# A change to a kernel

A Trainium2 kernel in Tile. Each change is traced through the code before it is run; then its result is given, and at the end why.

## The inputs

From the reference program:

~~~python
D_MODEL = 1024
BATCH = 1
SEQ = 128
DEPTH = 1
DEC_BATCH = 1
DEC_SEQ = 2048
PAST_LEN = 128
GRID_W = 64
N_MIXERS = 2
HGRN_EXPAND = 128
HGRN_HEADS = D_MODEL // HGRN_EXPAND
HGRN_DK = HGRN_EXPAND
HGRN_DV = D_MODEL // HGRN_HEADS
CHUNK = 32
N_HGRN = (DEPTH + N_MIXERS - 1) // N_MIXERS
N_CONV = DEPTH // N_MIXERS
CONV_W = 3
D_FF = 2816
N_MOD = 6
EPS = 1e-6
kernel_name = "hybrid_hgrn2_shortconv_dit_step"
_drawn_inputs = setup_inputs
def setup_inputs(seed: int = 0) -> dict:
    key = jax.random.key(seed)
    ks = jax.random.split(key, 22)
    hk = HGRN_HEADS * HGRN_DK
    hv = HGRN_HEADS * HGRN_DV
    def nrm(k, shape, scale):
        return jax.random.normal(k, shape, jnp.float32) * scale
    return {
        "x_prompt": nrm(ks[0], (BATCH, SEQ, D_MODEL), 1.0),
        "x_sample": nrm(ks[1], (DEC_BATCH, DEC_SEQ, D_MODEL), 1.0),
        "state_hgrn": nrm(ks[2], (DEC_BATCH, N_HGRN, 2, HGRN_HEADS, HGRN_DK, HGRN_DV), 0.5),
        "c": nrm(ks[3], (DEC_BATCH, D_MODEL), 1.0),
        "c_ctx": nrm(ks[4], (D_MODEL,), 1.0),
        "ada_w": nrm(ks[5], (DEPTH, D_MODEL, N_MOD * D_MODEL), 0.5 * D_MODEL ** -0.5),
        "ada_b": nrm(ks[6], (DEPTH, N_MOD * D_MODEL), 0.02),
        "norm_mix_w": 1.0 + nrm(ks[7], (DEPTH, D_MODEL), 0.05),
        "norm_ffn_w": 1.0 + nrm(ks[8], (DEPTH, D_MODEL), 0.05),
        "hgrn_w_in": nrm(ks[9], (N_HGRN, D_MODEL, 3 * hk + 2 * hv), D_MODEL ** -0.5),
        "hgrn_lower_bounds": nrm(ks[10], (2, N_HGRN + 1, hk), 0.1),
        "hgrn_gnorm_w": 1.0 + nrm(ks[11], (N_HGRN, HGRN_DV), 0.05),
        "hgrn_w_out": nrm(ks[12], (N_HGRN, hv, D_MODEL), hv ** -0.5),
        "sconv_w_in": nrm(ks[13], (N_CONV, D_MODEL, 3 * D_MODEL), D_MODEL ** -0.5),
        "sconv_conv_w": nrm(ks[14], (N_CONV, CONV_W, D_MODEL), CONV_W ** -0.5),
        "sconv_conv_b": nrm(ks[15], (N_CONV, D_MODEL), 0.01),
        "sconv_w_out": nrm(ks[16], (N_CONV, D_MODEL, D_MODEL), D_MODEL ** -0.5),
        "ffn_w_up": nrm(ks[17], (DEPTH, D_MODEL, 2 * D_FF), D_MODEL ** -0.5),
        "ffn_conv_w": nrm(ks[18], (DEPTH, CONV_W, D_FF), CONV_W ** -0.5),
        "ffn_conv_b": nrm(ks[19], (DEPTH, D_FF), 0.01),
        "ffn_w_down": nrm(ks[20], (DEPTH, D_FF, D_MODEL), D_FF ** -0.5),
        "final_norm_w": 1.0 + nrm(ks[21], (D_MODEL,), 0.05),
    }
def setup_inputs(seed=0):
    import zlib
    import numpy as np
    out = dict(_drawn_inputs(seed))
    spreads = {}
    factors = {'state_hgrn': 8.0, 'norm_ffn_w': 4.145, 'hgrn_gnorm_w': 5.545, 'ffn_conv_b': 26.512}
    for name, (base, spread) in spreads.items():
        noise = np.random.default_rng([zlib.crc32(name.encode()), seed]).standard_normal(out[name].shape)
        drawn = base * np.exp(spread * noise) if base else spread * noise
        out[name] = __import__('jax').numpy.asarray(drawn.astype(out[name].dtype))
    for name, factor in factors.items():
        out[name] = (out[name] * factor).astype(out[name].dtype)
    return out
~~~

## The kernel

This version passes the check below.

~~~python
from contextlib import ExitStack
import concourse.bass as bass
import concourse.tile as tile
from concourse import mybir
from concourse.masks import make_identity
from concourse._compat import with_exitstack
F32 = mybir.dt.float32
F16 = mybir.dt.float16
U32 = mybir.dt.uint32
AF = mybir.ActivationFunctionType
ALU = mybir.AluOpType
PSUM = bass.MemoryType.PSUM
DRAM = bass.MemoryType.DRAM
P = 128
D = 1024
KT = D // P
HEADS = 8
NLAT = 2048
NCTX = 128
NTOK = NLAT + NCTX
NCB = 22
ROW = 64
EPS = 1e-6
WS = 64.0
IWS = 1.0 / WS
PIECES = [(0, 512), (512, 512), (1024, 512), (1536, 512), (2048, 128)]
CTX = 4
PV_ADAB = 0
PV_NM = 48
PV_NF = 56
PV_FW = 64
PV_LB = 72
PV_GN = 104
PV_CW = 105
PV_CB = 171
PV_N = 193
@with_exitstack
def backbone_kernel(
    ctx: ExitStack,
    tc: tile.TileContext,
    xT: bass.AP,
    adaT: bass.AP,
    cc: bass.AP,
    pvec: bass.AP,
    w_in: bass.AP,
    w_out: bass.AP,
    w_up: bass.AP,
    w_down: bass.AP,
    state: bass.AP,
    yT: bass.AP,
    st_out: bass.AP,
):
    nc = tc.nc
    V = nc.vector
    A = nc.scalar
    T = nc.tensor
    G = nc.gpsimd
    sb = ctx.enter_context(tc.tile_pool(name="sb", bufs=1))
    ps = ctx.enter_context(tc.tile_pool(name="ps", bufs=4, space=PSUM))
    dr = ctx.enter_context(tc.tile_pool(name="dr", bufs=1, space=DRAM))
    uid = [0]
    def tl(shape, dt, tag, bufs=1):
        uid[0] += 1
        return sb.tile(shape, dt, tag=tag, name=f"{tag}_{uid[0]}", bufs=bufs)
    def pt(shape, tag, dt=F32):
        uid[0] += 1
        return ps.tile(shape, dt, tag=tag, name=f"{tag}_{uid[0]}", bufs=4)
    BUFS = {
        "q": 2, "f": 2, "k": 1, "W": 1, "V": 1, "R": 1, "qh": 1, "kh": 1,
        "qi": 1, "ks": 1, "kT": 1, "v": 2, "Am": 1, "SF": 2, "SB": 1,
        "og": 1, "o16": 1, "oT": 1, "qx": 1, "kx": 1,
        "op": 5, "qb": 5, "kvb": 5, "sg": 5,
    }
    def rt(shape, dt, tag):
        return tl(shape, dt, tag, BUFS[tag])
    EV = ["W", "V", "R", "k", "qh", "kh", "Am", "kT"]
    OD = ["q", "q", "f", "f", "v", "v", "qi", "ks"]
    LV = ["op", "qb", "kvb", "sg"]
    I32 = tl([P, P], F32, "I32")
    make_identity(nc, I32)
    I16 = tl([P, P], F16, "I16")
    V.tensor_copy(I16, I32)
    ones = tl([P, P], F32, "ones")
    G.memset(ones, 1.0)
    mh = tl([P, 4], F32, "mh")
    G.memset(mh, -0.5)
    m32 = tl([P, 512], F32, "m32")
    G.memset(m32, 0.0)
    G.memset(m32.rearrange("p (b c) -> p b c", c=32)[:, :, 0:1], 1.0)
    mk = tl([P, 2, 64], F32, "mk")
    G.memset(mk, 1.0)
    for hf in range(2):
        sl = slice(64 * hf, 64 * hf + 64)
        G.affine_select(out=mk[sl, 0], in_=mk[sl, 0], compare_op=ALU.is_ge, fill=0.0,
                        base=0, pattern=[[1, 64]], channel_multiplier=-1)
        G.affine_select(out=mk[sl, 1], in_=mk[sl, 1], compare_op=ALU.is_ge, fill=0.0,
                        base=0, pattern=[[-1, 64]], channel_multiplier=1)
    mku = mk.bitcast(U32)
    sel = []
    for i in range(1):
        t = tl([P, 2, 4, 64], F32, f"sel{i}")
        G.memset(t, 0.0)
        sel.append(t)
    pv = tl([P, PV_N], F32, "pv")
    nc.sync.dma_start(pv, pvec)
    cs = tl([P, 2, D], F32, "cs")
    for s in range(2):
        nc.sync.dma_start(cs[:, s], cc[s : s + 1, :].partition_broadcast(P))
    lbx = tl([P, 2, 2, 8], F32, "lbx")
    lbv = pv[:, PV_LB : PV_LB + 32].rearrange("p (d i h) -> p d i h", d=2, i=2)
    lbm = tl([P, 2, 8], F32, "lbm")
    V.tensor_tensor(lbm, lbv[:, :, 0], lbv[:, :, 1], ALU.max)
    for i in range(2):
        V.tensor_tensor(lbx[:, :, i], lbv[:, :, i], lbm, ALU.subtract)
    A.activation(lbx, lbx, AF.Exp)
    V.tensor_tensor(lbm, lbx[:, :, 0], lbx[:, :, 1], ALU.add)
    V.reciprocal(lbm, lbm)
    V.tensor_tensor(lbm, lbm, lbx[:, :, 0], ALU.mult)
    c0 = tl([P, 2, 8], F32, "c0")
    c1 = tl([P, 2, 8], F32, "c1")
    c1n = tl([P, 2, 8], F32, "c1n")
    V.tensor_scalar(c0, lbm, 0.5, 0.5, ALU.mult, ALU.add)
    V.tensor_scalar(c1, lbm, -0.5, 0.5, ALU.mult, ALU.add)
    V.tensor_scalar(c1n, lbm, 0.5, -0.5, ALU.mult, ALU.add)
    A.activation(cs, cs, AF.Silu)
    gw64 = tl([P, 1], F32, "gw64")
    V.tensor_scalar_mul(gw64, pv[:, PV_GN : PV_GN + 1], WS)
    cws = tl([P, 66], F32, "cws")
    V.tensor_scalar_mul(cws, pv[:, PV_CW : PV_CW + 66], IWS)
    mod = tl([P, 48, 2], F32, "mod")
    def ada(j0, j1):
        for j in range(j0, j1):
            raw = tl([P, D], F32, "wr", 2)
            nc.sync.dma_start(raw, adaT[j * P : (j + 1) * P, :])
            for s in range(2):
                junk = rt([P, D], F16, "og")
                V.scalar_tensor_tensor(junk, raw, 1.0, cs[:, s], ALU.mult, ALU.mult,
                                       accum_out=mod[:, j, s : s + 1])
        V.tensor_tensor(
            mod[:, j0:j1], mod[:, j0:j1],
            pv[:, PV_ADAB + j0 : PV_ADAB + j1].unsqueeze(2).to_broadcast([P, j1 - j0, 2]),
            ALU.add)
    wmod = tl([P, 2, 8, 2], F32, "wmod")
    def norm_scale(i, col, chunk):
        V.scalar_tensor_tensor(
            wmod[:, i], mod[:, 8 * chunk : 8 * chunk + 8], 1.0,
            pv[:, col : col + 8].unsqueeze(2).to_broadcast([P, 8, 2]), ALU.add, ALU.mult)
    def rstd_bc(sq_acc, n):
        nb = n // P
        pss = pt([P, 4], "sc")
        for j in range(nb):
            T.matmul(pss[:, j : j + 1], sq_acc[:, j * P : (j + 1) * P], ones[:, 0:1],
                     start=True, stop=True)
        r = tl([P, 4], F32, "rs", 2)
        V.tensor_scalar(r[:, :nb], pss[:, :nb], 1.0 / D, EPS, ALU.mult, ALU.add)
        r2 = tl([P, 4], F32, "rs2", 2)
        G.tensor_tensor(r2[:, :nb], r[:, :nb], mh[:, :nb], ALU.pow)
        bc = pt([P, 512], "sc")
        for j in range(nb):
            dg = tl([P, P], F32, "dg", 2)
            V.tensor_scalar_mul(dg, I32, r2[:, j : j + 1])
            T.matmul(bc[:, j * P : (j + 1) * P], ones, dg, start=True, stop=True)
        return bc
    def sumsq(xs, n, tags):
        acc = rt([P, 512], F32, tags[2])
        A.activation(acc[:, :n], xs[0][:, :n], AF.Square)
        for k in range(1, KT):
            sq = rt([P, 512], F32, tags[k % 2])
            A.activation(sq[:, :n], xs[k][:, :n], AF.Square)
            V.tensor_tensor(acc[:, :n], acc[:, :n], sq[:, :n], ALU.add)
        return acc
    def modulated(xs, bc, n, i, chunk, s, alloc, ttag):
        hs = []
        for k in range(KT):
            t = rt([P, 512], F32, ttag)
            V.scalar_tensor_tensor(t[:, :n], xs[k][:, :n], wmod[:, i, k, s : s + 1],
                                   bc[:, :n], ALU.mult, ALU.mult)
            h = alloc(k)
            sh = mod[:, 8 * chunk + k, s : s + 1]
            A.activation(h[:, 0, :], t[:, :n], AF.Identity, bias=sh)
            V.scalar_tensor_tensor(h[:, 1, :], t[:, :n], sh, h[:, 0, :], ALU.add, ALU.subtract)
            hs.append(h)
        return hs
    def load_w(src, dsthi, dstlo, scale=WS):
        raw = tl([P, D], F32, "wr", 2)
        nc.sync.dma_start(raw, src)
        r3 = raw.rearrange("p (k c) -> p k c", c=P)
        if isinstance(scale, float):
            A.activation(dsthi, r3, AF.Copy, scale=scale)
        else:
            A.activation(dsthi, r3, AF.Identity, scale=scale)
        V.scalar_tensor_tensor(dstlo, r3, scale, dsthi, ALU.mult, ALU.subtract)
    def mm3(out, whl, hhl, n, first, last):
        T.matmul(out, whl[0], hhl[:, 0, :n], start=first, stop=False)
        T.matmul(out, whl[0], hhl[:, 1, :n], start=False, stop=False)
        T.matmul(out, whl[1], hhl[:, 0, :n], start=False, stop=last)
    H = {}
    ada(0, 8)
    ada(8, 16)
    norm_scale(0, PV_NM, 1)
    for p, (t0, n) in enumerate(PIECES):
        tags = EV if p % 2 == 0 else OD
        xs = []
        for k in range(KT):
            x = rt([P, 512], F32, tags[k])
            nc.sync.dma_start(x[:, :n], xT[k * P : (k + 1) * P, t0 : t0 + n])
            xs.append(x)
        acc = sumsq(xs, n, ["op", "qb", "kvb"])
        bc = rstd_bc(acc, n)
        def alloc(k, n=n):
            if n == 512:
                return tl([P, 2, 512], F16, "H", 32)
            return tl([P, 2, n], F16, "Hc", 8)
        H[p] = modulated(xs, bc, n, 0, 0, int(p == CTX), alloc, "sg")
    def blk(t, n):
        return t[:, :n].rearrange("p (b h c) -> p b h c", h=2, c=32)
    def half(t, n):
        return t[:, :n].rearrange("p (b h c) -> p b h c", h=2, c=64)
    def qtr(t, n):
        return t[:, :n].rearrange("p (b h g c) -> p b h g c", h=2, g=2, c=32)
    def direction(hd, p, n, d, qt, ft):
        nb = n // P
        a = d
        b = 1 - d
        kt_ = rt([P, 512], F32, "k")
        V.tensor_scalar(kt_[:, :n], ft[:, :n], c1n[:, d, hd : hd + 1], c1[:, d, hd : hd + 1],
                        ALU.mult, ALU.add)
        V.tensor_scalar(ft[:, :n], ft[:, :n], c1[:, d, hd : hd + 1], c0[:, d, hd : hd + 1],
                        ALU.mult, ALU.add)
        W = rt([P, 512], F32, "W")
        Vs = rt([P, 512], F32, "V")
        if d == 0:
            V.tensor_tensor_scan(W[:, :n], m32[:, :n], ft[:, :n], 1.0, ALU.max, ALU.mult)
            G.memset(Vs[:, n - 1 : n], 1.0)
            V.tensor_tensor_scan(Vs[:, : n - 1][:, ::-1], ft[:, 1:n][:, ::-1],
                                 m32[:, 1:n], 1.0, ALU.mult, ALU.max)
            last = 31
        else:
            V.tensor_tensor_scan(W[:, :n][:, ::-1], m32[:, :n], ft[:, :n][:, ::-1], 1.0,
                                 ALU.max, ALU.mult)
            G.memset(Vs[:, 0:1], 1.0)
            V.tensor_tensor_scan(Vs[:, 1:n], ft[:, : n - 1], m32[:, 1:n], 1.0,
                                 ALU.mult, ALU.max)
            last = 0
        R = rt([P, 512], F32, "R")
        V.reciprocal(blk(R, n)[:, :, a], blk(Vs, n)[:, :, a])
        V.reciprocal(blk(R, n)[:, :, b], blk(W, n)[:, :, b])
        qh = rt([P, 512], F32, "qh")
        kh = rt([P, 512], F32, "kh")
        V.tensor_tensor(blk(qh, n)[:, :, a], blk(qt, n)[:, :, a], blk(R, n)[:, :, a], ALU.mult)
        V.tensor_tensor(blk(qh, n)[:, :, b], blk(qt, n)[:, :, b], blk(W, n)[:, :, b], ALU.mult)
        V.tensor_tensor(blk(kh, n)[:, :, a], blk(kt_, n)[:, :, a], blk(Vs, n)[:, :, a], ALU.mult)
        V.tensor_tensor(blk(kh, n)[:, :, b], blk(kt_, n)[:, :, b], blk(R, n)[:, :, b], ALU.mult)
        Dh = tl([P, 4, 2, 1], F32, "Dh", 2)
        D128 = tl([P, 4, 1], F32, f"D128{d}", 2 if d == 0 else 6)
        W5 = qtr(W, n)
        V.tensor_tensor(Dh[:, :nb], W5[:, :, :, 0, last : last + 1],
                        W5[:, :, :, 1, last : last + 1], ALU.mult)
        V.tensor_tensor(D128[:, :nb], Dh[:, :nb, 0], Dh[:, :nb, 1], ALU.mult)
        qi = rt([P, 512], F32, "qi" if d == 0 else ("qb" if n == 512 else "qi"))
        ks = rt([P, 512], F32, "ks")
        qx = rt([P, 4, 64], F32, "qx")
        kx = rt([P, 4, 64], F32, "kx")
        ha, hb = a, b
        q5, k5, V5 = qtr(qt, n), qtr(kt_, n), qtr(Vs, n)
        qh5, kh5 = qtr(qh, n), qtr(kh, n)
        qi5, ks5 = qtr(qi, n), qtr(ks, n)
        qx4 = qx[:, :nb].rearrange("p b (g c) -> p b g c", g=2)
        kx4 = kx[:, :nb].rearrange("p b (g c) -> p b g c", g=2)
        def dbc(h, g):
            return W5[:, :, h, g, last : last + 1].to_broadcast([P, nb, 32])
        for h, dst in ((ha, qi5[:, :, ha]), (hb, qx4)):
            V.tensor_tensor(dst[:, :, a], q5[:, :, h, a], W5[:, :, h, a], ALU.mult)
            V.tensor_tensor(dst[:, :, b], qh5[:, :, h, b], dbc(h, a), ALU.mult)
        for h, dst in ((hb, ks5[:, :, hb]), (ha, kx4)):
            V.tensor_tensor(dst[:, :, b], k5[:, :, h, b], V5[:, :, h, b], ALU.mult)
            V.tensor_tensor(dst[:, :, a], kh5[:, :, h, a], dbc(h, b), ALU.mult)
        V.tensor_tensor(half(qi, n)[:, :, hb], qx[:, :nb],
                        Dh[:, :nb, ha].to_broadcast([P, nb, 64]), ALU.mult)
        V.tensor_tensor(half(ks, n)[:, :, ha], kx[:, :nb],
                        Dh[:, :nb, hb].to_broadcast([P, nb, 64]), ALU.mult)
        return qh, kh, qx, kx, qi, ks, D128
    spill = {}
    selc = [0]
    def forward(hd, p, wq, wvg, SF):
        t0, n = PIECES[p]
        nb = n // P
        hp = H[p]
        qt = rt([P, 512], F32, "q")
        fts = []
        for i in range(3):
            pj = pt([P, 512], "pj")
            for k in range(KT):
                mm3(pj[:, :n], (wq[i][:, 0, k], wq[i][:, 1, k]), hp[k], n, k == 0, k == KT - 1)
            if i == 0:
                A.activation(qt[:, :n], pj[:, :n], AF.Silu, scale=IWS)
            else:
                ft = rt([P, 512], F32, "f")
                A.activation(ft[:, :n], pj[:, :n], AF.Tanh, scale=0.5 * IWS)
                fts.append(ft)
        vt = rt([P, 512], F32, "v")
        if n == 512:
            sg = rt([P, 512], F32, "sg")
        else:
            sg = tl([P, n], F32, "sgc", 1)
        for j0 in range(0, nb, 2):
            m = min(2, nb - j0)
            pj = pt([P, 2, 2, P], "pj")
            for jj in range(m):
                tok = slice((j0 + jj) * P, (j0 + jj + 1) * P)
                o = pj[:, :, jj, :]
                for k in range(KT):
                    T.matmul(o, hp[k][:, 0, tok], wvg[:, 0, k], start=(k == 0), stop=False)
                    T.matmul(o, hp[k][:, 0, tok], wvg[:, 1, k], start=False, stop=False)
                    T.matmul(o, hp[k][:, 1, tok], wvg[:, 0, k], start=False, stop=(k == KT - 1))
            A.activation(vt[:, j0 * P : (j0 + m) * P].rearrange("p (b c) -> p b c", c=P),
                         pj[:, 0, :m], AF.Copy, scale=IWS)
            A.activation(sg[:, j0 * P : (j0 + m) * P].rearrange("p (b c) -> p b c", c=P),
                         pj[:, 1, :m], AF.Silu, scale=IWS)
        se = sel[0]
        selc[0] += 1
        tfb = pt([P, 2, 4, 64], "sc")
        toff = pt([P, 4, 64], "sc")
        dd = []
        for d in range(2):
            r = direction(hd, p, n, d, qt, fts[d])
            dd.append(r)
            qh, kh, qx, kx, qi, ks, D128 = r
            for j in range(nb):
                for hf in range(2):
                    c = slice(j * P + 64 * hf, j * P + 64 * hf + 64)
                    T.matmul(tfb[64 * hf : 64 * hf + 64, d, j], kh[:, c], qh[:, c],
                             start=True, stop=True)
            for j in range(nb):
                T.matmul(toff[64 * d : 64 * d + 64, j], kx[:, j], qx[:, j], start=True, stop=True)
        V.copy_predicated(se[:, :, :nb], mku.unsqueeze(2).to_broadcast([P, 2, nb, 64]),
                          tfb[:, :, :nb])
        Am = rt([P, 4, 2, 64], F32, "Am")
        for hf in range(2):
            sl = slice(64 * hf, 64 * hf + 64)
            V.tensor_tensor(Am[sl, :nb, hf], se[sl, 0, :nb], se[sl, 1, :nb], ALU.add)
            A.activation(Am[sl, :nb, 1 - hf], toff[sl, :nb], AF.Copy)
        if n == 512:
            op = rt([P, 512], F32, "op")
            kvb = rt([P, 512], F32, "kvb")
        else:
            op = tl([P, n], F32, "opc", 1)
            kvb = None
        for d in range(2):
            ks, D128 = dd[d][5], dd[d][6]
            pk = pt([P, 512], "sc")
            for j in range(nb):
                T.transpose(pk[:, j * P : (j + 1) * P], ks[:, j * P : (j + 1) * P], I32)
            kT = rt([P, 512], F32, "kT")
            A.activation(kT[:, :n], pk[:, :n], AF.Copy)
            pkv = pt([P, 512], "sc")
            for j in range(nb):
                c = slice(j * P, (j + 1) * P)
                T.matmul(pkv[:, c], kT[:, c], vt[:, c], start=True, stop=True)
            if p == CTX:
                so = tl([P, P], F32, "so", 1)
                A.activation(so, pkv[:, :P], AF.Copy)
                nc.sync.dma_start(st_out[d, hd], so)
            elif d == 1:
                A.activation(kvb, pkv, AF.Copy)
            else:
                Snext = rt([P, 4, P], F32, "SF")
                for j in range(nb):
                    dst = SF[:, j + 1] if j + 1 < nb else Snext[:, 0]
                    if j + 1 < nb or p < CTX - 1:
                        V.scalar_tensor_tensor(dst, SF[:, j], D128[:, j], pkv[:, j * P : (j + 1) * P],
                                               ALU.mult, ALU.add)
        po = pt([P, 512], "sc")
        for j in range(nb):
            c = slice(j * P, (j + 1) * P)
            T.matmul(po[:, c], Am[:, j].rearrange("p h c -> p (h c)"), vt[:, c],
                     start=True, stop=(p == CTX))
            if p != CTX:
                T.matmul(po[:, c], dd[0][4][:, c], SF[:, j], start=False, stop=True)
        A.activation(op[:, :n], po[:, :n], AF.Copy)
        live = (op, kvb, sg, dd[1][4], dd[1][6])
        return live, (Snext if p != CTX else None)
    def finish(hd, p, op, sg):
        t0, n = PIECES[p]
        nb = n // P
        ss = tl([P, 4], F32, "ss", 2)
        for j in range(nb):
            jk = tl([P, P], F32, "jk", 1)
            A.activation(jk, op[:, j * P : (j + 1) * P], AF.Square, accum_out=ss[:, j : j + 1])
        r = tl([P, 4], F32, "rs", 2)
        V.tensor_scalar(r[:, :nb], ss[:, :nb], 1.0 / P, EPS, ALU.mult, ALU.add)
        r2 = tl([P, 4], F32, "rs2", 2)
        G.tensor_tensor(r2[:, :nb], r[:, :nb], mh[:, :nb], ALU.pow)
        og = rt([P, 512], F32, "og")
        for j in range(nb):
            c = slice(j * P, (j + 1) * P)
            V.scalar_tensor_tensor(og[:, c], op[:, c], r2[:, j : j + 1], sg[:, c],
                                   ALU.mult, ALU.mult)
        o16 = rt([P, 2, 512], F16, "o16")
        A.activation(o16[:, 0, :n], og[:, :n], AF.Copy)
        V.tensor_tensor(o16[:, 1, :n], og[:, :n], o16[:, 0, :n], ALU.subtract)
        pT = pt([P, 2, 512], "sc", F16)
        for i in range(2):
            for j in range(nb):
                c = slice(j * P, (j + 1) * P)
                T.transpose(pT[:, i, c], o16[:, i, c], I16)
        oT = rt([P, 2, 512], F16, "oT")
        A.activation(oT[:, :, :n], pT[:, :, :n], AF.Copy)
        sp = dr.tile([P, 2, n], F16, tag=f"sp{hd}_{p}", name=f"sp{hd}_{p}")
        nc.sync.dma_start(sp, oT[:, :, :n])
        spill[hd, p] = sp
    def backward(hd, lives):
        SB = rt([P, 4, P], F32, "SB")
        nc.sync.dma_start(SB[:, 3], state[1, hd])
        for p in range(CTX - 1, -1, -1):
            op, kvb, sg, qb, D128 = lives[p]
            po = pt([P, 512], "sc")
            SBn = rt([P, 4, P], F32, "SB") if p > 0 else None
            for j in range(3, -1, -1):
                c = slice(j * P, (j + 1) * P)
                T.matmul(po[:, c], qb[:, c], SB[:, j], start=True, stop=True)
                dst = SB[:, j - 1] if j > 0 else (SBn[:, 3] if p > 0 else None)
                if dst is not None:
                    V.scalar_tensor_tensor(dst, SB[:, j], D128[:, j], kvb[:, c],
                                           ALU.mult, ALU.add)
            V.tensor_tensor(op, po, op, ALU.add)
            finish(hd, p, op, sg)
            SB = SBn
    BUFS["SB"] = 2
    for hd in range(HEADS):
        wq = []
        for i in range(3):
            w = tl([P, 2, KT, P], F16, "wp", 4)
            load_w(w_in[hd, i], w[:, 0], w[:, 1])
            wq.append(w)
        wvg = tl([P, 2, KT, 2 * P], F16, "wvg", 1)
        for i in range(2):
            load_w(w_in[hd, 3 + i], wvg[:, 0, :, i * P : (i + 1) * P],
                   wvg[:, 1, :, i * P : (i + 1) * P])
        SF = rt([P, 4, P], F32, "SF")
        nc.sync.dma_start(SF[:, 0], state[0, hd])
        lives = {}
        for p in range(len(PIECES)):
            lives[p], SF = forward(hd, p, wq, wvg, SF)
        backward(hd, lives)
        finish(hd, CTX, lives[CTX][0], lives[CTX][2])
        if hd < 4:
            ada(16 + 8 * hd, 24 + 8 * hd)
    norm_scale(1, PV_NF, 4)
    g64 = tl([P, 2, 8, 2], F32, "g64")
    for i, chunk in enumerate((2, 5)):
        V.tensor_scalar_mul(g64[:, i], mod[:, 8 * chunk : 8 * chunk + 8], IWS)
    wo = []
    for i in range(4):
        w = tl([P, 2, KT, P], F16, "wp", 4)
        wo.append(w)
    for i, tg in enumerate(("wvg", "cs")):
        w2 = tl([P, 2, 2, KT, P], F16, tg, 1)
        wo += [w2[:, 0], w2[:, 1]]
    for m in range(KT):
        load_w(w_out[m], wo[m][:, 0], wo[m][:, 1], gw64)
    X = {}
    H2 = {}
    hc = []
    for p, (t0, n) in enumerate(PIECES):
        s = int(p == CTX)
        tags = EV if p % 2 == 0 else OD
        ogs = []
        if p == CTX:
            ogc = tl([P, HEADS, 2, n], F16, "wr", 2)
        for k in range(HEADS):
            t = rt([P, 2, 512], F16, tags[k]) if p != CTX else ogc[:, k]
            nc.sync.dma_start(t[:, :, :n], spill[k, p])
            ogs.append(t)
        xs = []
        for m in range(KT):
            x = tl([P, 512], F32, "H", 32) if n == 512 else tl([P, n], F32, "Hc", 8)
            nc.sync.dma_start(x, xT[m * P : (m + 1) * P, t0 : t0 + n])
            xs.append(x)
            pj = pt([P, 512], "pj")
            for k in range(HEADS):
                mm3(pj[:, :n], (wo[m][:, 0, k], wo[m][:, 1, k]), ogs[k], n, k == 0, k == KT - 1)
            V.scalar_tensor_tensor(x, pj[:, :n], g64[:, 0, m, s : s + 1], x, ALU.mult, ALU.add)
        X[p] = xs
        acc = sumsq(xs, n, ["og", "o16", "oT"])
        bc = rstd_bc(acc, n)
        def alloc(k, p=p, n=n):
            if p < 2:
                return rt([P, 2, 512], F16, LV[(8 * p + k) % 4])
            if p < CTX:
                return rt([P, 2, 512], F16, (EV if p == 2 else OD)[k])
            if k == 0:
                hc.append(tl([P, KT, 2, n], F16, "cs", 1))
            return hc[0][:, k]
        H2[p] = modulated(xs, bc, n, 1, 3, s, alloc, "SB")
    def final_norm(p):
        t0, n = PIECES[p]
        acc = sumsq(X[p], n, ["op", "qb", "kvb"])
        bc = rstd_bc(acc, n)
        for m in range(KT):
            y = rt([P, 512], F32, "SB")
            V.scalar_tensor_tensor(y[:, :n], X[p][m], pv[:, PV_FW + m : PV_FW + m + 1],
                                   bc[:, :n], ALU.mult, ALU.mult)
            nc.sync.dma_start(yT[m * P : (m + 1) * P, t0 : t0 + n], y[:, :n])
    for cb in range(NCB):
        if cb % 2 == 0:
            w2 = tl([P, 2, 2, KT, P], F16, "wvg", 1)
            wa, wg = w2[:, 0], w2[:, 1]
        else:
            wa = tl([P, 2, KT, P], F16, "wp", 4)
            wg = tl([P, 2, KT, P], F16, "wp", 4)
        load_w(w_up[cb, 0], wa[:, 0], wa[:, 1])
        load_w(w_up[cb, 1], wg[:, 0], wg[:, 1])
        wd = tl([P, 2, KT, P], F16, "wp", 4)
        load_w(w_down[cb], wd[:, 0], wd[:, 1])
        w0 = cws[:, cb : cb + 1]
        w1 = cws[:, 22 + cb : 23 + cb]
        w2_ = cws[:, 44 + cb : 45 + cb]
        cbias = pv[:, PV_CB + cb : PV_CB + cb + 1]
        for p, (t0, n) in enumerate(PIECES):
            s = int(p == CTX)
            hp = H2[p]
            pa = pt([P, 512], "pj")
            pg = pt([P, 512], "pj")
            for pp, w in ((pa, wa), (pg, wg)):
                for k in range(KT):
                    mm3(pp[:, :n], (w[:, 0, k], w[:, 1, k]), hp[k], n, k == 0, k == KT - 1)
            y = rt([P, 512], F32, "SF")
            A.activation(y[:, :n], pa[:, :n], AF.Identity, bias=cbias, scale=w1)
            row = ROW if n == 512 else n
            y3 = y[:, :n].rearrange("p (r c) -> p r c", c=row)
            a3 = pa[:, :n].rearrange("p (r c) -> p r c", c=row)
            V.scalar_tensor_tensor(y3[:, :, 1:], a3[:, :, : row - 1], w0, y3[:, :, 1:],
                                   ALU.mult, ALU.add)
            V.scalar_tensor_tensor(y3[:, :, : row - 1], a3[:, :, 1:], w2_, y3[:, :, : row - 1],
                                   ALU.mult, ALU.add)
            A.activation(y[:, :n], y[:, :n], AF.Silu)
            V.scalar_tensor_tensor(y[:, :n], pg[:, :n], IWS, y[:, :n], ALU.mult, ALU.mult)
            u = rt([P, 2, 512], F16, "o16" if (cb + p) % 2 else "oT")
            A.activation(u[:, 0, :n], y[:, :n], AF.Copy)
            V.tensor_tensor(u[:, 1, :n], y[:, :n], u[:, 0, :n], ALU.subtract)
            for m in range(KT):
                pd = pt([P, 512], "sc")
                mm3(pd[:, :n], (wd[:, 0, m], wd[:, 1, m]), u, n, True, True)
                x = X[p][m]
                V.scalar_tensor_tensor(x, pd[:, :n], g64[:, 1, m, s : s + 1], x,
                                       ALU.mult, ALU.add)
            if cb == NCB - 1:
                final_norm(p)
def kernel(**inputs):
    import numpy as np
    import concourse.bacc as bacc
    from concourse.bass_utils import run_bass_kernel_spmd as run
    g = {k: np.asarray(v) for k, v in inputs.items()}
    f = np.ascontiguousarray
    def cols(a):
        return a.reshape(-1, P).T
    xT = f(np.concatenate([g["x_sample"][0], g["x_prompt"][0]], axis=0).T)
    adaT = f(g["ada_w"][0].T)
    cc = f(np.concatenate([g["c"], g["c_ctx"][None]], axis=0))
    pvec = f(np.concatenate(
        [cols(g["ada_b"][0]), cols(g["norm_mix_w"][0]), cols(g["norm_ffn_w"][0]),
         cols(g["final_norm_w"]), cols(g["hgrn_lower_bounds"]), cols(g["hgrn_gnorm_w"][0]),
         cols(g["ffn_conv_w"][0]), cols(g["ffn_conv_b"][0])], axis=1))
    w_in = f(g["hgrn_w_in"][0].reshape(KT, P, 5, HEADS, P).transpose(3, 2, 1, 0, 4)
             .reshape(HEADS, 5, P, D))
    w_out = f(g["hgrn_w_out"][0].reshape(HEADS, P, KT, P).transpose(2, 1, 0, 3).reshape(KT, P, D))
    w_up = f(g["ffn_w_up"][0].reshape(KT, P, 2, NCB, P).transpose(3, 2, 1, 0, 4)
             .reshape(NCB, 2, P, D))
    w_down = f(g["ffn_w_down"][0].reshape(NCB, P, D))
    state = f(g["state_hgrn"][0, 0])
    arrays = {"xT": xT, "adaT": adaT, "cc": cc, "pvec": pvec, "w_in": w_in, "w_out": w_out,
              "w_up": w_up, "w_down": w_down, "state": state}
    outs = {"yT": (D, NTOK), "st_out": (2, HEADS, P, P)}
    nc = bacc.Bacc("TRN2", target_bir_lowering=False, num_devices=1)
    args = {k: nc.dram_tensor(k, a.shape, mybir.dt.from_np(a.dtype), kind="ExternalInput").ap()
            for k, a in arrays.items()}
    for k, shape in outs.items():
        args[k] = nc.dram_tensor(k, shape, F32, kind="ExternalOutput").ap()
    with tile.TileContext(nc) as tc:
        backbone_kernel(tc, **args)
    r = run(nc, [arrays], core_ids=[0]).results[0]
    y = r["yT"].T
    return f(y[None, NLAT:]), f(y[None, :NLAT]), r["st_out"][None, None]
~~~

## The check

Each version is built for the chip and then run in the instruction-level simulator with its race detector on. The run must end, and the outputs must be finite and agree with the reference within bounds. A version can fail by a data race, a semaphore race, a deadlock, NaN or inf, wrong values, a read of memory that it has not written, or a refusal by the build. The simulator fills memory that was never written with NaN and refuses most reads of bytes that still belong to an earlier tile. Tile gives a tile its slot at its first write; tiles of one tag take their slots in the order in which the code first writes them, while other ready work may be reordered; a deadlock over slots is found when the kernel is built.

## Change 1, to the kernel above

~~~diff
--- before.py
+++ after.py
@@ -33,12 +33,14 @@
 PV_GN = 104
 PV_CW = 105
 PV_CB = 171
-PV_N = 193
+PV_C = 193
+PV_N = 209
 @with_exitstack
 def backbone_kernel(
     ctx: ExitStack,
     tc: tile.TileContext,
     xT: bass.AP,
+    ada01: bass.AP,
     adaT: bass.AP,
     cc: bass.AP,
     pvec: bass.AP,
@@ -67,9 +69,10 @@
         return ps.tile(shape, dt, tag=tag, name=f"{tag}_{uid[0]}", bufs=4)
     BUFS = {
         "q": 2, "f": 2, "k": 1, "W": 1, "V": 1, "R": 1, "qh": 1, "kh": 1,
-        "qi": 1, "ks": 1, "kT": 1, "v": 2, "Am": 1, "SF": 2, "SB": 1,
+        "qi": 1, "ks": 1, "kT": 1, "v": 2, "Am": 1, "SF": 2, "SB": 2,
         "og": 1, "o16": 1, "oT": 1, "qx": 1, "kx": 1,
-        "op": 5, "qb": 5, "kvb": 5, "sg": 5,
+        "op": 5, "qb": 4, "kvb": 4, "sg": 5,
+        "wp": 8, "wr": 2, "ar": 1,
     }
     def rt(shape, dt, tag):
         return tl(shape, dt, tag, BUFS[tag])
@@ -103,9 +106,7 @@
         sel.append(t)
     pv = tl([P, PV_N], F32, "pv")
     nc.sync.dma_start(pv, pvec)
-    cs = tl([P, 2, D], F32, "cs")
-    for s in range(2):
-        nc.sync.dma_start(cs[:, s], cc[s : s + 1, :].partition_broadcast(P))
+    cst = tl([P, 2, KT], F32, "cst")
     lbx = tl([P, 2, 2, 8], F32, "lbx")
     lbv = pv[:, PV_LB : PV_LB + 32].rearrange("p (d i h) -> p d i h", d=2, i=2)
     lbm = tl([P, 2, 8], F32, "lbm")
@@ -122,57 +123,87 @@
     V.tensor_scalar(c0, lbm, 0.5, 0.5, ALU.mult, ALU.add)
     V.tensor_scalar(c1, lbm, -0.5, 0.5, ALU.mult, ALU.add)
     V.tensor_scalar(c1n, lbm, 0.5, -0.5, ALU.mult, ALU.add)
-    A.activation(cs, cs, AF.Silu)
+    A.activation(cst, pv[:, PV_C : PV_C + 16].rearrange("p (s k) -> p s k", s=2), AF.Silu)
     gw64 = tl([P, 1], F32, "gw64")
     V.tensor_scalar_mul(gw64, pv[:, PV_GN : PV_GN + 1], WS)
     cws = tl([P, 66], F32, "cws")
     V.tensor_scalar_mul(cws, pv[:, PV_CW : PV_CW + 66], IWS)
     mod = tl([P, 48, 2], F32, "mod")
-    def ada(j0, j1):
-        for j in range(j0, j1):
-            raw = tl([P, D], F32, "wr", 2)
-            nc.sync.dma_start(raw, adaT[j * P : (j + 1) * P, :])
-            for s in range(2):
-                junk = rt([P, D], F16, "og")
-                V.scalar_tensor_tensor(junk, raw, 1.0, cs[:, s], ALU.mult, ALU.mult,
-                                       accum_out=mod[:, j, s : s + 1])
+    def ada_add(j0, j1, acc):
         V.tensor_tensor(
-            mod[:, j0:j1], mod[:, j0:j1],
+            mod[:, j0:j1], acc,
             pv[:, PV_ADAB + j0 : PV_ADAB + j1].unsqueeze(2).to_broadcast([P, j1 - j0, 2]),
             ALU.add)
+    def ada_first(chunk):
+        pr = [pt([2, 512], "pj") for _ in range(2)]
+        for k in range(KT):
+            raw = rt([P, D], F32, "wp")
+            nc.sync.dma_start(raw, ada01[chunk, k])
+            for i in range(2):
+                T.matmul(pr[i], cst[:, :, k], raw[:, i * 512 : (i + 1) * 512],
+                         start=(k == 0), stop=(k == KT - 1))
+        row = rt([2, D], F32, "wr")
+        for i in range(2):
+            A.activation(row[:, i * 512 : (i + 1) * 512], pr[i], AF.Copy)
+        pc = pt([P, KT, 2], "sc")
+        for k in range(KT):
+            T.transpose(pc[:, k], row[:, k * P : (k + 1) * P], I32[:2, :2])
+        ada_add(8 * chunk, 8 * chunk + 8, pc)
+    def ada_one(j):
+        raw = rt([P, D], F32, "ar")
+        nc.sync.dma_start(raw, adaT[(j - 16) * P : (j - 15) * P, :])
+        for s in range(2):
+            junk = rt([P, D], F16, "og")
+            V.scalar_tensor_tensor(junk, raw, 1.0, cs[s], ALU.mult, ALU.mult,
+                                   accum_out=mod[:, j, s : s + 1])
     wmod = tl([P, 2, 8, 2], F32, "wmod")
     def norm_scale(i, col, chunk):
         V.scalar_tensor_tensor(
             wmod[:, i], mod[:, 8 * chunk : 8 * chunk + 8], 1.0,
             pv[:, col : col + 8].unsqueeze(2).to_broadcast([P, 8, 2]), ALU.add, ALU.mult)
-    def rstd_bc(sq_acc, n):
+    def rstd_bc(pss, n):
         nb = n // P
-        pss = pt([P, 4], "sc")
-        for j in range(nb):
-            T.matmul(pss[:, j : j + 1], sq_acc[:, j * P : (j + 1) * P], ones[:, 0:1],
-                     start=True, stop=True)
         r = tl([P, 4], F32, "rs", 2)
         V.tensor_scalar(r[:, :nb], pss[:, :nb], 1.0 / D, EPS, ALU.mult, ALU.add)
         r2 = tl([P, 4], F32, "rs2", 2)
         G.tensor_tensor(r2[:, :nb], r[:, :nb], mh[:, :nb], ALU.pow)
         bc = pt([P, 512], "sc")
         for j in range(nb):
-            dg = tl([P, P], F32, "dg", 2)
+            dg = tl([P, P], F32, "dg", 1)
             V.tensor_scalar_mul(dg, I32, r2[:, j : j + 1])
             T.matmul(bc[:, j * P : (j + 1) * P], ones, dg, start=True, stop=True)
         return bc
-    def sumsq(xs, n, tags):
+    def sumsq_pe(xs, n, tags):
+        nb = n // P
+        pr = pt([1, 512], "pj")
+        for k in range(KT):
+            sq = rt([P, 512], F32, tags[k % len(tags)])
+            A.activation(sq[:, :n], xs[k][:, :n], AF.Square)
+            T.matmul(pr[:, :n], ones[:, 0:1], sq[:, :n], start=(k == 0), stop=(k == KT - 1))
+        row = rt([1, 512], F32, "og")
+        A.activation(row[:, :n], pr[:, :n], AF.Copy)
+        pss = pt([P, 4], "sc")
+        for j in range(nb):
+            T.matmul(pss[:, j : j + 1], row[:, j * P : (j + 1) * P], ones[0:1, 0:1],
+                     start=True, stop=True)
+        return pss
+    def sumsq(xs, n, tags, eng):
+        nb = n // P
         acc = rt([P, 512], F32, tags[2])
         A.activation(acc[:, :n], xs[0][:, :n], AF.Square)
         for k in range(1, KT):
             sq = rt([P, 512], F32, tags[k % 2])
             A.activation(sq[:, :n], xs[k][:, :n], AF.Square)
-            V.tensor_tensor(acc[:, :n], acc[:, :n], sq[:, :n], ALU.add)
-        return acc
+            eng.tensor_tensor(acc[:, :n], acc[:, :n], sq[:, :n], ALU.add)
+        pss = pt([P, 4], "sc")
+        for j in range(nb):
+            T.matmul(pss[:, j : j + 1], acc[:, j * P : (j + 1) * P], ones[:, 0:1],
+                     start=True, stop=True)
+        return pss
     def modulated(xs, bc, n, i, chunk, s, alloc, ttag):
         hs = []
         for k in range(KT):
-            t = rt([P, 512], F32, ttag)
+            t = rt([P, 512], F32, ttag[k % len(ttag)])
             V.scalar_tensor_tensor(t[:, :n], xs[k][:, :n], wmod[:, i, k, s : s + 1],
                                    bc[:, :n], ALU.mult, ALU.mult)
             h = alloc(k)
@@ -182,7 +213,7 @@
             hs.append(h)
         return hs
     def load_w(src, dsthi, dstlo, scale=WS):
-        raw = tl([P, D], F32, "wr", 2)
+        raw = rt([P, D], F32, "wr")
         nc.sync.dma_start(raw, src)
         r3 = raw.rearrange("p (k c) -> p k c", c=P)
         if isinstance(scale, float):
@@ -195,23 +226,45 @@
         T.matmul(out, whl[0], hhl[:, 1, :n], start=False, stop=False)
         T.matmul(out, whl[1], hhl[:, 0, :n], start=False, stop=last)
     H = {}
-    ada(0, 8)
-    ada(8, 16)
-    norm_scale(0, PV_NM, 1)
-    for p, (t0, n) in enumerate(PIECES):
-        tags = EV if p % 2 == 0 else OD
-        xs = []
+    XS = {}
+    def load_x(p):
+        t0, n = PIECES[p]
+        XS[p] = []
+        if p == CTX:
+            xc = rt([P, KT, n], F32, "ar")
         for k in range(KT):
-            x = rt([P, 512], F32, tags[k])
+            if p == CTX:
+                x = xc[:, k]
+            else:
+                x = rt([P, 512], F32, (EV, OD, LV + LV, LV + LV)[p][k])
             nc.sync.dma_start(x[:, :n], xT[k * P : (k + 1) * P, t0 : t0 + n])
-            xs.append(x)
-        acc = sumsq(xs, n, ["op", "qb", "kvb"])
-        bc = rstd_bc(acc, n)
-        def alloc(k, n=n):
+            XS[p].append(x)
+    def norm1(p, pss):
+        n = PIECES[p][1]
+        bc = rstd_bc(pss, n)
+        def alloc(k):
             if n == 512:
                 return tl([P, 2, 512], F16, "H", 32)
             return tl([P, 2, n], F16, "Hc", 8)
-        H[p] = modulated(xs, bc, n, 0, 0, int(p == CTX), alloc, "sg")
+        H[p] = modulated(XS[p], bc, n, 0, 0, int(p == CTX), alloc, ["SB"])
+    SQ = ["o16", "oT", "SF", "SF"]
+    load_x(0)
+    ps0 = sumsq_pe(XS[0], 512, SQ)
+    ada_first(1)
+    ada_first(0)
+    norm_scale(0, PV_NM, 1)
+    load_x(1)
+    norm1(0, ps0)
+    SQ3 = ["o16", "oT", "og"]
+    norm1(1, sumsq(XS[1], 512, SQ3, V))
+    load_x(2)
+    load_x(CTX)
+    cs = []
+    for s in range(2):
+        t = rt([P, D], F32, "wp")
+        nc.sync.dma_start(t, cc[s : s + 1, :].partition_broadcast(P))
+        A.activation(t, t, AF.Silu)
+        cs.append(t)
     def blk(t, n):
         return t[:, :n].rearrange("p (b h c) -> p b h c", h=2, c=32)
     def half(t, n):
@@ -231,14 +284,14 @@
         Vs = rt([P, 512], F32, "V")
         if d == 0:
             V.tensor_tensor_scan(W[:, :n], m32[:, :n], ft[:, :n], 1.0, ALU.max, ALU.mult)
-            G.memset(Vs[:, n - 1 : n], 1.0)
+            V.memset(Vs[:, n - 1 : n], 1.0)
             V.tensor_tensor_scan(Vs[:, : n - 1][:, ::-1], ft[:, 1:n][:, ::-1],
                                  m32[:, 1:n], 1.0, ALU.mult, ALU.max)
             last = 31
         else:
             V.tensor_tensor_scan(W[:, :n][:, ::-1], m32[:, :n], ft[:, :n][:, ::-1], 1.0,
                                  ALU.max, ALU.mult)
-            G.memset(Vs[:, 0:1], 1.0)
+            V.memset(Vs[:, 0:1], 1.0)
             V.tensor_tensor_scan(Vs[:, 1:n], ft[:, : n - 1], m32[:, 1:n], 1.0,
                                  ALU.mult, ALU.max)
             last = 0
@@ -310,9 +363,9 @@
                 tok = slice((j0 + jj) * P, (j0 + jj + 1) * P)
                 o = pj[:, :, jj, :]
                 for k in range(KT):
-                    T.matmul(o, hp[k][:, 0, tok], wvg[:, 0, k], start=(k == 0), stop=False)
-                    T.matmul(o, hp[k][:, 0, tok], wvg[:, 1, k], start=False, stop=False)
-                    T.matmul(o, hp[k][:, 1, tok], wvg[:, 0, k], start=False, stop=(k == KT - 1))
+                    T.matmul(o, hp[k][:, 0, tok], wvg[0][:, k], start=(k == 0), stop=False)
+                    T.matmul(o, hp[k][:, 0, tok], wvg[1][:, k], start=False, stop=False)
+                    T.matmul(o, hp[k][:, 1, tok], wvg[0][:, k], start=False, stop=(k == KT - 1))
             A.activation(vt[:, j0 * P : (j0 + m) * P].rearrange("p (b c) -> p b c", c=P),
                          pj[:, 0, :m], AF.Copy, scale=IWS)
             A.activation(sg[:, j0 * P : (j0 + m) * P].rearrange("p (b c) -> p b c", c=P),
@@ -426,126 +479,159 @@
             V.tensor_tensor(op, po, op, ALU.add)
             finish(hd, p, op, sg)
             SB = SBn
-    BUFS["SB"] = 2
     for hd in range(HEADS):
         wq = []
         for i in range(3):
-            w = tl([P, 2, KT, P], F16, "wp", 4)
+            w = rt([P, 2, KT, P], F16, "wp")
             load_w(w_in[hd, i], w[:, 0], w[:, 1])
             wq.append(w)
-        wvg = tl([P, 2, KT, 2 * P], F16, "wvg", 1)
+        wvg = [rt([P, KT, 2 * P], F16, "wp") for _ in range(2)]
         for i in range(2):
-            load_w(w_in[hd, 3 + i], wvg[:, 0, :, i * P : (i + 1) * P],
-                   wvg[:, 1, :, i * P : (i + 1) * P])
+            load_w(w_in[hd, 3 + i], wvg[0][:, :, i * P : (i + 1) * P],
+                   wvg[1][:, :, i * P : (i + 1) * P])
         SF = rt([P, 4, P], F32, "SF")
         nc.sync.dma_start(SF[:, 0], state[0, hd])
         lives = {}
         for p in range(len(PIECES)):
             lives[p], SF = forward(hd, p, wq, wvg, SF)
+            if hd == 0 and p < 3:
+                norm1(p + 2, sumsq(XS[p + 2], PIECES[p + 2][1], SQ3, V))
+                if p == 0:
+                    load_x(3)
+            j = 16 + 5 * (hd - 1) + p
+            if hd > 0 and j < 48:
+                ada_one(j)
         backward(hd, lives)
         finish(hd, CTX, lives[CTX][0], lives[CTX][2])
-        if hd < 4:
-            ada(16 + 8 * hd, 24 + 8 * hd)
+    ada_add(16, 48, mod[:, 16:48])
     norm_scale(1, PV_NF, 4)
     g64 = tl([P, 2, 8, 2], F32, "g64")
     for i, chunk in enumerate((2, 5)):
         V.tensor_scalar_mul(g64[:, i], mod[:, 8 * chunk : 8 * chunk + 8], IWS)
     wo = []
-    for i in range(4):
-        w = tl([P, 2, KT, P], F16, "wp", 4)
+    for m in range(KT):
+        w = rt([P, 2, KT, P], F16, "wp")
+        load_w(w_out[m], w[:, 0], w[:, 1], gw64)
         wo.append(w)
-    for i, tg in enumerate(("wvg", "cs")):
-        w2 = tl([P, 2, 2, KT, P], F16, tg, 1)
-        wo += [w2[:, 0], w2[:, 1]]
-    for m in range(KT):
-        load_w(w_out[m], wo[m][:, 0], wo[m][:, 1], gw64)
     X = {}
     H2 = {}
+    OG = {}
     hc = []
-    for p, (t0, n) in enumerate(PIECES):
-        s = int(p == CTX)
-        tags = EV if p % 2 == 0 else OD
-        ogs = []
-        if p == CTX:
-            ogc = tl([P, HEADS, 2, n], F16, "wr", 2)
-        for k in range(HEADS):
-            t = rt([P, 2, 512], F16, tags[k]) if p != CTX else ogc[:, k]
-            nc.sync.dma_start(t[:, :, :n], spill[k, p])
-            ogs.append(t)
-        xs = []
+    def load_og(p, heads, tags):
+        n = PIECES[p][1]
+        for k in heads:
+            if p == CTX:
+                if k == 0:
+                    OG[p, -1] = rt([P, HEADS, 2, n], F16, "wr")
+                t = OG[p, -1][:, k]
+            elif tags is None:
+                t = tl([P, 2, 512], F16, "H", 32)
+            else:
+                t = rt([P, 2, 512], F16, tags[k])
+            nc.sync.dma_start(t, spill[k, p])
+            OG[p, k] = t
+    def load_res(p):
+        t0, n = PIECES[p]
+        X[p] = []
         for m in range(KT):
             x = tl([P, 512], F32, "H", 32) if n == 512 else tl([P, n], F32, "Hc", 8)
             nc.sync.dma_start(x, xT[m * P : (m + 1) * P, t0 : t0 + n])
-            xs.append(x)
+            X[p].append(x)
+    def project(p, heads):
+        n = PIECES[p][1]
+        s = int(p == CTX)
+        for m in range(KT):
             pj = pt([P, 512], "pj")
-            for k in range(HEADS):
-                mm3(pj[:, :n], (wo[m][:, 0, k], wo[m][:, 1, k]), ogs[k], n, k == 0, k == KT - 1)
+            for k in heads:
+                mm3(pj[:, :n], (wo[m][:, 0, k], wo[m][:, 1, k]), OG[p, k], n,
+                    k == heads[0], k == heads[-1])
+            x = X[p][m]
             V.scalar_tensor_tensor(x, pj[:, :n], g64[:, 0, m, s : s + 1], x, ALU.mult, ALU.add)
-        X[p] = xs
-        acc = sumsq(xs, n, ["og", "o16", "oT"])
-        bc = rstd_bc(acc, n)
+    EARLY = list(range(HEADS - 1))
+    LATE = [HEADS - 1]
+    for p in (0, 1):
+        load_og(p, EARLY, None)
+        load_res(p)
+        project(p, EARLY)
+    for p, (t0, n) in enumerate(PIECES):
+        s = int(p == CTX)
+        if p < 2:
+            load_og(p, LATE, EV if p == 0 else OD)
+            project(p, LATE)
+        else:
+            load_og(p, EARLY + LATE, EV if p == 2 else OD)
+            load_res(p)
+            project(p, EARLY + LATE)
+        bc = rstd_bc(sumsq(X[p], n, ["og", "o16", "oT"], G), n)
         def alloc(k, p=p, n=n):
             if p < 2:
-                return rt([P, 2, 512], F16, LV[(8 * p + k) % 4])
+                return rt([P, 2, 512], F16, LV[k % 4])
             if p < CTX:
                 return rt([P, 2, 512], F16, (EV if p == 2 else OD)[k])
             if k == 0:
-                hc.append(tl([P, KT, 2, n], F16, "cs", 1))
+                hc.append(rt([P, KT, 2, n], F16, "ar"))
             return hc[0][:, k]
-        H2[p] = modulated(xs, bc, n, 1, 3, s, alloc, "SB")
+        H2[p] = modulated(X[p], bc, n, 1, 3, s, alloc, ["SB"])
     def final_norm(p):
         t0, n = PIECES[p]
-        acc = sumsq(X[p], n, ["op", "qb", "kvb"])
-        bc = rstd_bc(acc, n)
+        bc = rstd_bc(sumsq(X[p], n, ["op", "qb", "kvb"], G), n)
         for m in range(KT):
-            y = rt([P, 512], F32, "SB")
+            y = rt([P, 512], F32, LV[m % 4])
             V.scalar_tensor_tensor(y[:, :n], X[p][m], pv[:, PV_FW + m : PV_FW + m + 1],
                                    bc[:, :n], ALU.mult, ALU.mult)
             nc.sync.dma_start(yT[m * P : (m + 1) * P, t0 : t0 + n], y[:, :n])
-    for cb in range(NCB):
-        if cb % 2 == 0:
-            w2 = tl([P, 2, 2, KT, P], F16, "wvg", 1)
-            wa, wg = w2[:, 0], w2[:, 1]
-        else:
-            wa = tl([P, 2, KT, P], F16, "wp", 4)
-            wg = tl([P, 2, KT, P], F16, "wp", 4)
-        load_w(w_up[cb, 0], wa[:, 0], wa[:, 1])
-        load_w(w_up[cb, 1], wg[:, 0], wg[:, 1])
-        wd = tl([P, 2, KT, P], F16, "wp", 4)
-        load_w(w_down[cb], wd[:, 0], wd[:, 1])
+    def up(cb, p, wa, wg, utag):
+        n = PIECES[p][1]
+        hp = H2[p]
         w0 = cws[:, cb : cb + 1]
         w1 = cws[:, 22 + cb : 23 + cb]
-        w2_ = cws[:, 44 + cb : 45 + cb]
+        w2 = cws[:, 44 + cb : 45 + cb]
         cbias = pv[:, PV_CB + cb : PV_CB + cb + 1]
+        pa = pt([P, 512], "pj")
+        pg = pt([P, 512], "pj")
+        for pp, w in ((pa, wa), (pg, wg)):
+            for k in range(KT):
+                mm3(pp[:, :n], (w[:, 0, k], w[:, 1, k]), hp[k], n, k == 0, k == KT - 1)
+        y = rt([P, 512], F32, "SF")
+        A.activation(y[:, :n], pa[:, :n], AF.Identity, bias=cbias, scale=w1)
+        row = ROW if n == 512 else n
+        y3 = y[:, :n].rearrange("p (r c) -> p r c", c=row)
+        a3 = pa[:, :n].rearrange("p (r c) -> p r c", c=row)
+        V.scalar_tensor_tensor(y3[:, :, 1:], a3[:, :, : row - 1], w0, y3[:, :, 1:],
+                               ALU.mult, ALU.add)
+        V.scalar_tensor_tensor(y3[:, :, : row - 1], a3[:, :, 1:], w2, y3[:, :, : row - 1],
+                               ALU.mult, ALU.add)
+        A.activation(y[:, :n], y[:, :n], AF.Silu)
+        V.scalar_tensor_tensor(y[:, :n], pg[:, :n], IWS, y[:, :n], ALU.mult, ALU.mult)
+        u = rt([P, 2, 512], F16, utag)
+        A.activation(u[:, 0, :n], y[:, :n], AF.Copy)
+        V.tensor_tensor(u[:, 1, :n], y[:, :n], u[:, 0, :n], ALU.subtract)
+        return u
+    for c2 in range(0, NCB, 2):
+        ws = []
+        for cb in (c2, c2 + 1):
+            wa = rt([P, 2, KT, P], F16, "wp")
+            load_w(w_up[cb, 0], wa[:, 0], wa[:, 1])
+            wg = rt([P, 2, KT, P], F16, "wp")
+            load_w(w_up[cb, 1], wg[:, 0], wg[:, 1])
+            ws.append((wa, wg))
+        wd = []
+        for cb in (c2, c2 + 1):
+            w = rt([P, 2, KT, P], F16, "wp")
+            load_w(w_down[cb], w[:, 0], w[:, 1])
+            wd.append(w)
         for p, (t0, n) in enumerate(PIECES):
             s = int(p == CTX)
-            hp = H2[p]
-            pa = pt([P, 512], "pj")
-            pg = pt([P, 512], "pj")
-            for pp, w in ((pa, wa), (pg, wg)):
-                for k in range(KT):
-                    mm3(pp[:, :n], (w[:, 0, k], w[:, 1, k]), hp[k], n, k == 0, k == KT - 1)
-            y = rt([P, 512], F32, "SF")
-            A.activation(y[:, :n], pa[:, :n], AF.Identity, bias=cbias, scale=w1)
-            row = ROW if n == 512 else n
-            y3 = y[:, :n].rearrange("p (r c) -> p r c", c=row)
-            a3 = pa[:, :n].rearrange("p (r c) -> p r c", c=row)
-            V.scalar_tensor_tensor(y3[:, :, 1:], a3[:, :, : row - 1], w0, y3[:, :, 1:],
-                                   ALU.mult, ALU.add)
-            V.scalar_tensor_tensor(y3[:, :, : row - 1], a3[:, :, 1:], w2_, y3[:, :, : row - 1],
-                                   ALU.mult, ALU.add)
-            A.activation(y[:, :n], y[:, :n], AF.Silu)
-            V.scalar_tensor_tensor(y[:, :n], pg[:, :n], IWS, y[:, :n], ALU.mult, ALU.mult)
-            u = rt([P, 2, 512], F16, "o16" if (cb + p) % 2 else "oT")
-            A.activation(u[:, 0, :n], y[:, :n], AF.Copy)
-            V.tensor_tensor(u[:, 1, :n], y[:, :n], u[:, 0, :n], ALU.subtract)
+            us = [up(c2 + i, p, ws[i][0], ws[i][1], (("o16", "oT"), ("SB", "SB"))[i][p % 2])
+                  for i in range(2)]
             for m in range(KT):
                 pd = pt([P, 512], "sc")
-                mm3(pd[:, :n], (wd[:, 0, m], wd[:, 1, m]), u, n, True, True)
+                for i in range(2):
+                    mm3(pd[:, :n], (wd[i][:, 0, m], wd[i][:, 1, m]), us[i], n, i == 0, i == 1)
                 x = X[p][m]
                 V.scalar_tensor_tensor(x, pd[:, :n], g64[:, 1, m, s : s + 1], x,
                                        ALU.mult, ALU.add)
-            if cb == NCB - 1:
+            if c2 == NCB - 2:
                 final_norm(p)
 def kernel(**inputs):
     import numpy as np
@@ -556,12 +642,13 @@
     def cols(a):
         return a.reshape(-1, P).T
     xT = f(np.concatenate([g["x_sample"][0], g["x_prompt"][0]], axis=0).T)
-    adaT = f(g["ada_w"][0].T)
+    ada01 = f(g["ada_w"][0][:, : 2 * D].reshape(KT, P, 2, D).transpose(2, 0, 1, 3))
+    adaT = f(g["ada_w"][0][:, 2 * D :].T)
     cc = f(np.concatenate([g["c"], g["c_ctx"][None]], axis=0))
     pvec = f(np.concatenate(
         [cols(g["ada_b"][0]), cols(g["norm_mix_w"][0]), cols(g["norm_ffn_w"][0]),
          cols(g["final_norm_w"]), cols(g["hgrn_lower_bounds"]), cols(g["hgrn_gnorm_w"][0]),
-         cols(g["ffn_conv_w"][0]), cols(g["ffn_conv_b"][0])], axis=1))
+         cols(g["ffn_conv_w"][0]), cols(g["ffn_conv_b"][0]), cols(cc)], axis=1))
     w_in = f(g["hgrn_w_in"][0].reshape(KT, P, 5, HEADS, P).transpose(3, 2, 1, 0, 4)
              .reshape(HEADS, 5, P, D))
     w_out = f(g["hgrn_w_out"][0].reshape(HEADS, P, KT, P).transpose(2, 1, 0, 3).reshape(KT, P, D))
@@ -569,7 +656,7 @@
              .reshape(NCB, 2, P, D))
     w_down = f(g["ffn_w_down"][0].reshape(NCB, P, D))
     state = f(g["state_hgrn"][0, 0])
-    arrays = {"xT": xT, "adaT": adaT, "cc": cc, "pvec": pvec, "w_in": w_in, "w_out": w_out,
+    arrays = {"xT": xT, "ada01": ada01, "adaT": adaT, "cc": cc, "pvec": pvec, "w_in": w_in, "w_out": w_out,
               "w_up": w_up, "w_down": w_down, "state": state}
     outs = {"yT": (D, NTOK), "st_out": (2, HEADS, P, P)}
     nc = bacc.Bacc("TRN2", target_bir_lowering=False, num_devices=1)
~~~

### Trace

1. Hunks in order.
 - `PV_C`/`PV_N = 209`: pvec gains 16 columns. `ada01` is a new input.
 - `BUFS`: SB 2 throughout, qb and kvb 5 to 4, wp 8, wr 2, ar 1. Tags cs and wvg vanish.
 - `cst` [P,2,8] replaces the resident `cs`. `ada` splits into `ada_add`, `ada_first` (TensorE) and `ada_one` (VectorE).
 - `rstd_bc` takes `pss`. `sumsq_pe` is new, `sumsq` takes an engine, dg drops to 1, and `ttag` is a list.
 - The prologue has `load_x` and `norm1`, with pieces 2 to 4 normed inside head 0.
 - Edge memsets go from G to V. `wvg` becomes two wp tiles.
 - `ada_one` is spread over heads 1 to 7. Output projection is split into EARLY and LATE.
 - FFN runs in block pairs with `up`. Host arrays follow.

2. Space. Does it still fit?
 - Removed per partition: cs 8192, wvg 8192, one qb and one kvb 4096, one dg 512, total 20992 bytes.
 - Added: four wp 16384, ar 4096, pv 64, cst 64, total 20608.
 - The full sum of the new version: constants about 8096; working tags q through sg 86016; wp 32768; wr 8192; ar 4096; H 65536; Hc 4096; dg, sgc, opc, so, jk and small statistics 2848. That makes 211648, or about 211968 if small tiles round to 32 bytes.
 - The usable space is about 208 KiB, and the total is 384 bytes below the earlier one. It fits.

3. Host layout.
 - `cols(cc)` reshapes (2,1024) to 16 rows of 128, so column s*8+k holds cc[s, k*128+p]. The view "(s k)" matches.
 - `ada01[chunk, k]` is ada_w[k*128+p, chunk*1024+c], shape [128,1024].
 - `adaT` now has 4096 rows. For j=16 rows 0:128 are read, for j=47 rows 3968:4096. In bounds.

4. `ada_first`.
 - `T.matmul(pr[i], cst[:, :, k], raw[...])` has K=128, M=2, N=512, one bank each. `start=(k == 0)` falls once per bank, so the two interleaved groups do not clear each other.
 - `row` [2,1024] is filled in both halves before the transposes. Transpose k turns [2,128] into `pc[:, k]` [128,2] with `I32[:2, :2]`. Thus pc[p,k,s] = row[s, k*128+p], the former mod layout.
 - `ada_add` has one PSUM input, `acc`, and the other is SBUF: legal for VectorE.
 - Chunks 1 and 0 precede `norm_scale(0, PV_NM, 1)` and `norm1(0)`. Written before read.

5. `sumsq_pe`.
 - ones[:,0:1] against sq gives [1,512] accumulated over 8 trips, start at k=0, stop at k=7.
 - `row` [1,512] then supplies lhsT with K=1, M=128 against `ones[0:1, 0:1]`, one column of `pss` each. Each start clears written bits, not data, as the Trainium skill's PSUM page states, and no column accumulates again. Columns 0:4 are all written for n=512.
 - ps0 stays live over two `pc` tiles and one `bc`. Tag sc has 4 banks, and each pc is released by `ada_add`. No cycle.

6. Could head 0 starve on qb or kvb, now 4 each?
 - `load_x(2)` takes 2 of each LV tag. forward(0,0) takes 1, total 3.
 - norm1(2) ends the two. `load_x(3)` takes 2: total 3. forward(0,1) makes 4. norm1(3) frees 2, leaving 2. Pieces 2 and 3 bring it to 4.
 - CTX uses tag qi for its d=1 tile and `kvb = None`, so a fifth is never wanted. H[p+2] is ready before forward(0,p+2), including H[4] after p=2.
 - In the next head, p=0 needs one slot that backward(…,3) has released earlier in code order. Closed.

7. Other prologue tags.
 - XS[0] occupies the eight EV tags, XS[1] the OD tags (q, f, v twice, qi, ks once). Both end before forward(0,0).
 - XS[CTX] holds ar [8,128] F32 = 4096 bytes until head 0, p=2. `ada_one` first takes ar in head 1.
 - SQ3 and SB do not occur in `forward`, so in-loop norms meet no live holder. One dg buffer only serialises multiply and matmul.

8. wp over the heads.
 - The two `cs` tiles hold 2 of 8 slots to the last `ada_one`. Each head writes 3 wq and 2 wvg, 5 of the remaining 6. Head hd+1 takes the sixth and waits for forward matmuls that precede it.
 - wvg[0] is 8*256*2 = 4096 bytes; i=0 fills columns 0:128, i=1 fills 128:256 before `forward`.
 - Coverage of j: head 1 gives 16..20, head 4 gives 31..35, head 7 gives 46, 47 and stops. All 32 columns are written before `ada_add(16, 48, mod[:, 16:48])`.
 - The eight `wo` tiles need all 8 slots. cs has its last reader in head 7, p=1, and wq/wvg in head 7, p=4. Both come earlier.

9. H slots, 32.
 - OG[0] 7, X[0] 8, OG[1] 7, X[1] 8 make 30, after forward(7) ends the H tiles. The EARLY projections free 14. X[2] and X[3] then bring the live count to 32 exactly. H2 goes to other tags. No overflow.
 - LATE tiles use kT and ks. OG[2] in EV ends at project(2), before H2[2] takes EV; OG[3] and OD likewise.
 - OG[CTX] in wr is 8*2*128*2 = 4096 bytes. hc in ar is the same size, after the last `ada_one`.

10. Values of the split projection. EARLY starts at k=0 and stops at 6; LATE has both flags at k=7. Both sums are scaled by g64 and added to x, giving the same total over eight heads. spill[7,p] is read only in LATE or in the p≥2 loads, after its write in code order.

11. FFN.
 - Six wp tiles per pair fit in 8. pa and pg of two blocks use 4 pj banks.
 - u for i=0 alternates o16 and oT; i=1 uses SB with 2 buffers of 2048 bytes, free after `modulated`.
 - `pd` starts only at i=0's first matmul and stops at i=1's last: six products. c2 runs 0..20, so 22 blocks are covered and `final_norm` fires at c2=20.
 - H2[0] and H2[1] fill all 4 qb and kvb slots. final_norm(0) follows both ups on piece 0, which end H2[0] and free two. Its `sumsq` needs one each, and the y tiles cycle over LV. For p=1 more are free. Closed.

12. Engine moves. `V.memset` on Vs columns precedes the scan of the remaining columns, so Vs is fully written. `eng.tensor_tensor` with G touches only SBUF tiles acc and sq, never PSUM. GpSimd's later acc reads stay in the same partitions that each core wrote, and both they and the PE readers are ordered by Tile.

13. Weighing. No fault is found. The riskiest new accesses are the XS[3] tiles sharing the four-deep qb and kvb tags with live head data, closed by `norm1(p + 2, ...)` preceding `load_x(3)`, and the exact fill of wp by `wo`. The forecast is that the version passes, with residual doubt on the thin space margin and the small-shape TensorE operands.

Verdict before the run: it passes the check (chance of passing: 87 in 100).

### Result

The version passed the check.

## Why change 1 passed

A near version deadlocked:

~~~text
DeadlockException: Deadlock detected!
Tile ar_657_3156 (needed by I-3157, InstDMACopy from kernel.py::154) is waiting for a slot of tag 'ar' of pool 'sb' (bufs=1); all of that tag's slots are held by ar_607_2821.
Tile V_132_597 (needed by I-599, InstMemset from kernel.py::285) is waiting for a slot of tag 'V' of pool 'sb' (bufs=1); all of that tag's slots are held by V_120_550.
Tile q_106_359 (needed by I-385, InstActivation from kernel.py::340) is waiting for a slot of tag 'q' of pool 'sb' (bufs=2); all of that tag's slots are held by q_62_253, q_63_255.
[cut]
~~~

From that version to this one (the hunks that bear on the fault; 3 others are left out):

~~~diff
--- before.py
+++ after.py
@@ -251,4 +256,8 @@
     load_x(1)
     norm1(0, ps0)
+    SQ3 = ["o16", "oT", "og"]
+    norm1(1, sumsq(XS[1], 512, SQ3, V))
+    load_x(2)
+    load_x(CTX)
     cs = []
     for s in range(2):
@@ -486,8 +495,8 @@
         for p in range(len(PIECES)):
             lives[p], SF = forward(hd, p, wq, wvg, SF)
-            if hd == 0 and p < CTX:
-                if p > 0:
-                    load_x(p + 1)
-                norm1(p + 1, sumsq(XS[p + 1], PIECES[p + 1][1], ["o16", "oT", "og"], V))
+            if hd == 0 and p < 3:
+                norm1(p + 2, sumsq(XS[p + 2], PIECES[p + 2][1], SQ3, V))
+                if p == 0:
+                    load_x(3)
             j = 16 + 5 * (hd - 1) + p
             if hd > 0 and j < 48:
~~~

`load_x(1)` puts piece 1 in the OD tags, so XS[1] fills both `q` buffers. `forward(0, 0)` then needs a `q` for `qt`. Here `norm1(1, sumsq(XS[1], 512, SQ3, V))` stands before the head loop, so the last readers of XS[1] precede that request. Their `pss` and `bc` also come first in PSUM tag `sc`.

The near version traced `norm1(p + 1, ...)` after `forward`, so at p=0 piece 1 was still unread. The message says `q_106_359`, needed by I-385, waits on `q_62_253` and `q_63_255`. These are likely `qt` and two XS[1] tiles.

Later readers alone would not lock, since ready work may move. The cycle closes through `sc`. `bc` for piece 1 is first written after `tfb`, `toff`, `pk`, `pkv` and `po` of `forward(0, 0)`. `tfb` needs `qh`, which needs `qt`, and `modulated` cannot release XS[1] without `bc`. The `V` wait likely follows from the stalled `direction`, and the `ar` wait from later blocked work.

The deciding rule is the stated first-write order within a tag. The message confirms the held `q` slots but does not print the `sc` link. Piece 2 avoids the trap by using the LV tags, and the context piece by using `ar`.

On a chip. No chip run of this version is shown, and a pass in the simulator leaves that open.

The trace in hindsight. The forecast was right. Step 7 decided it: "Both end before forward(0,0)" is true of XS[0] and XS[1], and is exactly what the near version lacked. Step 5 followed tag `sc` only for `ps0` in the prologue, and no step followed it from `forward(0, 0)` to `norm1(1)`, the link that makes a late `norm1(1)` fatal. Step 13 ranked XS[3] on `qb` and `kvb` as riskiest, while the near run failed on XS[1] in `q`.

One harmless slip stands in step 5: `ps0` does not stay live over `bc`, since `rstd_bc` reads `pss` into `r`, and the first matmul into `bc` depends on `r` through `r2` and `dg`. No other false step was found. Recounted: 211648 bytes against about 208 KiB; `qb` peaks at 4 in head 0; H peaks at 32; `ada_one` covers 16 to 47. The result settles the doubts on space and on small TensorE operands for the build and simulator only.

To carry over. When a load leaves too few free slots of a tag that a later stage also writes, check that its last readers are written before that stage, and follow every other tag those readers need, PSUM included, for a place queued behind the stage.
